# A change to a kernel

A Trainium2 kernel in Tile for eight cores. Each change is traced through the code before it is run; then its result is given, and at the end why.

## The inputs

From the reference program:

~~~python
D_MODEL = 1024
BATCH = 1
SEQ = 256
DEPTH = 2
CTX_LEN = 256
GRID_W = 64
ATTN_WIDTH = D_MODEL // 2
RWKV_WIDTH = D_MODEL - ATTN_WIDTH
ATTN_QK_DIM = 64
ATTN_V_DIM = 2 * ATTN_QK_DIM
ATTN_HEADS = ATTN_WIDTH // ATTN_V_DIM
ROPE_THETA = 10000.0
Q_BLOCK = 128
SUBLN_EPS = 1e-5
RWKV_HEAD = 64
RWKV_HEADS = RWKV_WIDTH // RWKV_HEAD
DECAY_LORA = 32
AAA_LORA = 32
MV_LORA = 32
GATE_LORA = 96
LNX_EPS = 64e-5
IN_SIZES = (ATTN_WIDTH, ATTN_WIDTH, ATTN_WIDTH,
            RWKV_WIDTH, RWKV_WIDTH, RWKV_WIDTH,
            2 * DECAY_LORA, 2 * AAA_LORA, GATE_LORA)
N_IN = sum(IN_SIZES)
D_FF = 2816
N_EXPERTS = 8
TOP_K = 2
D_FF_EXPERT = 3584
NORM_EPS = 1e-6
kernel_name = "hybrid_diffattn_rwkv7_moe_dit"
~~~

The reference program's inputs, by name, type and shape, before any split over the cores:

~~~text
x: bfloat16 [1, 256, 1024]
c: bfloat16 [1, 1024]
ctx: bfloat16 [1, 256, 1024]
c_ctx: bfloat16 [1024]
ada_w: bfloat16 [2, 1024, 6144]
ada_b: bfloat16 [2, 6144]
norm1_g: bfloat16 [2, 1024]
norm2_g: bfloat16 [2, 1024]
w_in: bfloat16 [2, 1024, 3296]
w_out: bfloat16 [2, 1024, 1024]
diff_lambda: bfloat16 [2, 4, 64]
subln_g: bfloat16 [2, 128]
rwkv_mu: bfloat16 [2, 3, 2, 512]
rwkv_w0: bfloat16 [2, 2, 512]
rwkv_w2: bfloat16 [2, 2, 32, 512]
rwkv_a0: bfloat16 [2, 2, 512]
rwkv_a2: bfloat16 [2, 2, 32, 512]
rwkv_v0: bfloat16 [1, 512]
rwkv_v1: bfloat16 [1, 512, 32]
rwkv_v2: bfloat16 [1, 32, 512]
rwkv_g2: bfloat16 [2, 96, 512]
rwkv_k_k: bfloat16 [2, 512]
rwkv_k_a: bfloat16 [2, 512]
rwkv_r_k: bfloat16 [2, 512]
lnx_w: bfloat16 [2, 512]
lnx_b: bfloat16 [2, 512]
ffn_w1: bfloat16 [1, 1024, 2816]
ffn_w3: bfloat16 [1, 1024, 2816]
ffn_w2: bfloat16 [1, 2816, 1024]
router_w: bfloat16 [1, 1024, 8]
exp_w1: bfloat16 [1, 8, 1024, 3584]
exp_w3: bfloat16 [1, 8, 1024, 3584]
exp_w2: bfloat16 [1, 8, 3584, 1024]
final_g: bfloat16 [1024]
~~~

## The kernel

This version passes the check below. Parts that the changes do not touch are left out, as marked.

~~~python
import contextlib
import math
import ml_dtypes
import numpy as np
import concourse.bass as bass
from concourse import mybir
BF = mybir.dt.bfloat16
HF = mybir.dt.float16
F32 = mybir.dt.float32
F32R = mybir.dt.float32r
I32 = mybir.dt.int32
A = mybir.AluOpType
F = mybir.ActivationFunctionType
AX = mybir.AxisListType
GROUPS = [list(range(8))]
KAPPA = -math.exp(-0.5)
HEADS8 = ("core_a", "core_b", "hbm")
def input_shard_spec():
    s = HEADS8
    return {
        "rwkv_w0": (None, None, s),
        "rwkv_w2": (None, None, None, s),
        "rwkv_a0": (None, None, s),
        "rwkv_a2": (None, None, None, s),
        "rwkv_v0": (None, s),
        "rwkv_v2": (None, None, s),
        "rwkv_g2": (None, None, s),
        "rwkv_k_k": (None, s),
        "rwkv_k_a": (None, s),
        "rwkv_r_k": (None, s),
        "lnx_w": (None, s),
        "lnx_b": (None, s),
        "ffn_w1": (None, None, s),
        "ffn_w3": (None, None, s),
        "ffn_w2": (None, s, None),
        "exp_w1": (None, s, None, None),
        "exp_w3": (None, s, None, None),
        "exp_w2": (None, s, None, None),
    }
def _tables():
    p = np.arange(128)
    P, Q = np.meshgrid(p, p, indexing="ij")
    chunk = (P // 64) == (Q // 64)
    blk = (P // 16) == (Q // 16)
    lt, le, gt, ge = P < Q, P <= Q, P > Q, P >= Q
    mfull = np.stack([np.stack([lt & chunk, le & chunk]), np.stack([gt & chunk, ge & chunk])])
    m16t = np.stack([lt & blk, gt & blk])
    m16 = np.stack([gt & blk, lt & blk])
    ml = np.stack([gt & chunk & ~blk, lt & chunk & ~blk])
    ident = np.eye(128)
    cen = np.concatenate([ident, ident - ((P // 64) == (Q // 64)) / 64.0], axis=1)
    rot = np.zeros((128, 128))
    for b in range(0, 128, 32):
# ... lines 54 to 56 left out
    tri = (P < Q).astype(float)
    iota = np.broadcast_to(np.arange(256), (128, 256))
    cols = [
        mfull.transpose(2, 0, 1, 3).reshape(128, 512),
# ... lines 61 to 64 left out
        tri,
        iota,
        cen,
    ]
    bft = np.concatenate([c.astype(np.float32) for c in cols], axis=1)
    inv = 10000.0 ** (-np.arange(0, 32, 2, dtype=np.float32) / 32)
    t = np.arange(256)
# ... lines 72 to 75 left out
    f32t = np.concatenate([np.tile(cos, (2, 1)), np.tile(sin, (2, 1))], axis=1)
    return bft.astype(ml_dtypes.bfloat16), f32t.astype(np.float32), ident.astype(ml_dtypes.bfloat16)
def kernel(tc, ins, outs):
    Kernel(tc, ins, outs).run()
class Kernel:
    def __init__(self, tc, ins, outs):
        self.tc, self.nc, self.ins, self.out = tc, tc.nc, ins, outs[0]
        self.n = 0
        self.stack = contextlib.ExitStack()
        self.tanhs, self.lnset, self.lnlast = [], None, None
    def T(self, pool, shape, dt, tag, bufs=None):
        self.n += 1
        key = (getattr(pool, "name", id(pool)), tag)
        kw = {} if bufs is None else {"bufs": bufs}
        return pool.tile(list(shape), dt, name=f"{tag}_{self.n}", tag=tag, **kw)
    def PS(self, tag, shape=(128, 512), dt=F32, bufs=None):
        bufs = {"n0": 3, "n1": 3}.get(tag, bufs)
        return self.T(self.psum, shape, dt, tag, bufs)
    def exchange(self, pairs, **kw):
        tc = self.tc
        with tc.collective(replica_groups=GROUPS, shared_outs=[o for o, _ in pairs], sems=len(pairs)) as cc:
            incs = [cc.remote_dma_broadcast_einops(o, i, remote_sem=s, **kw) for s, (o, i) in zip(cc.sems, pairs)]
            for s, inc, (o, _) in zip(cc.sems, incs, pairs):
                cc.wait_inc(s, inc, acquire=[o])
    def gather(self, *pairs):
        self.exchange(pairs, repeat="R p f -> S p R f")
    def a2a(self, *pairs):
        self.exchange(pairs, rearrange="R P S F -> S P R F")
    def warm(self, n, after, tag="pj"):
        ps = self.PS(tag)
        for j in range(n):
            i = self.nc.tensor.matmul(ps[:], lhsT=self.onesb[:], rhs=self.mfull, start=j == 0, stop=j == n - 1)
            if j == 0:
                self.nosync(i, *after)
    def nosync(self, later, *earlier):
        for e in earlier:
            if e is not None:
                self.after(later, e, sync=False)
    def logexp(self):
        i = self.nc.scalar.preload_act_table_set("natural_log_exp_and_others")
        self.nosync(i, *self.tanhs)
        self.tanhs = []
        self.lnset = i
    def tanh(self, out, in_, **kw):
        i = self.nc.scalar.activation(out=out, in_=in_, func=F.Tanh, **kw)
        self.tanhs.append(i)
        if self.lnlast is not None:
            self.nosync(i, self.lnlast)
        return i
    def rsqrt(self, out, in_, scale, eps):
        bias = 0.0 if eps is None else self.eps[eps][: out.shape[0], :]
        i = self.nc.scalar.activation(out=out, in_=in_, func=F.Ln, scale=scale, bias=bias)
        self.nosync(i, self.lnset)
        self.lnlast = self.nc.scalar.activation(out=out, in_=out, func=F.Exp, scale=-0.5)
    def run(self):
        tc = self.tc
        with tc.sbuf_pool(name="per", bufs=1) as per:
            self.per = per
            pscm = tc.psum_pool(name="ps", bufs=2)
            self.psum = pscm.__enter__()
            with tc.sbuf_pool(name="ffn", bufs=1) as self.ffnp:
                with tc.sbuf_pool(name="l0", bufs=1) as self.wp:
                    adap = tc.sbuf_pool(name="adap", bufs=1, side="right")
                    self.adap = adap.__enter__()
                    with tc.sbuf_pool(name="emb", bufs=1) as self.emb:
                        self.setup()
                    def between():
                        self.own_tokens()
                        yield
                        yield from self.setup2()
                        adap.__exit__(None, None, None)
                        self.wl1 = self.enter(tc.sbuf_pool(name="wl1", bufs=1, side="right"))
                        self.layer1_tiles()
                    with tc.sbuf_pool(name="o0", bufs=1) as op:
                        with tc.sbuf_pool(name="m0", bufs=1) as pool:
                            self.mixer(0, pool, op, between)
                        self.mixer_out(0, op)
                self.ewp = self.enter(tc.sbuf_pool(name="ewp", bufs=1, side="right"))
                self.layer0()
            with tc.sbuf_pool(name="o1", bufs=1) as op:
                with tc.sbuf_pool(name="m1", bufs=1, reuse_waits="tile") as pool:
                    H1 = self.norm_gather(pool, 1, 0, 64, "h1")
                    self.h = lambda k, s: H1[k // 4][:, :, k % 4, 32 * s : 32 * s + 32]
                    self.hall = lambda k: H1[k // 4][:, :, k % 4, :].rearrange("p r (s t) -> p s r t", s=2)
                    self.mixer(1, pool, op)
                with tc.sbuf_pool(name="moe", bufs=1, reuse_waits="tile") as self.mp:
                    self.moe_buffers()
                    self.mixer_out(1, op)
                    H3 = self.norm_gather(self.mp, 1, 1, 32, "h3")
                    pscm.__exit__(None, None, None)
                    with tc.psum_pool(name="mps", bufs=1, reuse_waits="tile") as self.psum:
                        self.moe(H3)
                    with tc.psum_pool(name="fps", bufs=1, reuse_waits="tile") as self.psum:
                        self.combine()
            self.stack.close()
    def enter(self, cm):
        return self.stack.enter_context(cm)
    def load(self, out, in_, after=None):
        i = self.nc.sync.dma_start(out=out, in_=in_)
        if after is not None:
            self.after(i, after)
        return i
    def after(self, later, earlier, sync=True):
        cls = mybir.DependencyClass.Sync if sync else mybir.DependencyClass.NoSync
        info = mybir.DependencyInfo(cls, mybir.DependencyReason.DATA)
        self.tc.add_manual_dep(later.ins, earlier.ins.name, info, reason="paced load")
    def setup(self):
        nc, ins, per, wp = self.nc, self.ins, self.per, self.wp
        T = self.T
# ... lines 185 to 191 left out
        idt = T(per, [128, 128], BF, "idt")
        self.idb = idt[:]
        raA = T(self.emb, [32, 128], BF, "raA")
        raB = T(self.emb, [38, 128], BF, "raB")
# ... lines 196 to 222 left out
        idf = T(per, [128, 128], F32, "idf")
        idh = T(per, [128, 128], HF, "idh")
        id2 = T(per, [128, 64], F32, "id2")
        w0 = T(per, [1, 2, 128], BF, "w0row")
# ... lines 227 to 229 left out
        for e in (1e-6, 1e-5, 64e-5):
            t = T(per, [128, 1], F32, f"eps{len(self.eps)}")
            v.memset(t[:], e)
            self.eps[e] = t
        v.memset(onesb[:], 1.0)
        v.tensor_copy(out=onesr[:], in_=onesb[:])
        v.tensor_copy(out=idh[:], in_=idt[:])
        v.tensor_copy(out=idf[:], in_=idt[:])
        for d in range(2):
            v.tensor_copy(out=id2[64 * d : 64 * d + 64, :], in_=idt[64 * d : 64 * d + 64, 64 * d : 64 * d + 64])
        self.onesr, self.onesb, self.idf, self.idh, self.id2 = onesr, onesb, idf[:], idh, id2[:]
        pc = T(per, [128, 166], F32, "pc")
        pa = self.PS("n0", (128, 32), BF)
# ... lines 243 to 248 left out
        th = T(per, [128, 2, 8], F32, "cth")
# ... lines 250 to 257 left out
        M = T(per, [128, 2, 6, 8, 2], F32, "M")
# ... lines 259 to 285 left out
        self.rotm, self.trim, self.iota = cb[:, 1280:1408], cb[:, 1408:1536], cb[:, 1536:1792]
# ... lines 287 to 316 left out
        nc.scalar.copy(out=ph[0:64, :], in_=pb[:, 0:19])
        nc.scalar.copy(out=ph[64:128, :], in_=pb[:, 0:19])
# ... lines 319 to 338 left out
    def diags(self, l, pool):
        nc, T, der, ph = self.nc, self.T, self.der, self.ph
        for j in (1, 2, 0):
            t = T(pool, [128, 3, 128], HF, f"mixd{l}{j}")
            c = 6 * l + 2 * j
            for i, co in enumerate((der[:, 3 * l + j : 3 * l + j + 1], ph[:, c : c + 1], ph[:, c + 1 : c + 2])):
                x = (nc.gpsimd if l else nc.vector).tensor_scalar(out=t[:, i, :], in0=self.idh[:], scalar1=co, scalar2=None, op0=A.mult)
                if l:
                    self.nosync(x, self.bhlast)
            self.mixd[l, j] = t
    def setup2(self):
        nc, ins, per, wp, T = self.nc, self.ins, self.per, self.wp, self.T
# ... lines 351 to 359 left out
        self.after(red, self.hlast, sync=False)
# ... lines 361 to 385 left out
        tp = self.PS("pj", (128, 512), BF)
        for q in range(4):
            nc.tensor.transpose(tp[:, q * 128 : q * 128 + 128], wvr[:, q * 128 : q * 128 + 128], self.idb)
        nc.scalar.copy(out=wvt[:].rearrange("p q n -> p (q n)"), in_=tp[:])
# ... lines 390 to 392 left out
        nc.scalar.copy(out=pay2[:, 20:68].bitcast(HF), in_=ep[:, 0:96])
# ... lines 394 to 415 left out
    def layer1_tiles(self):
        self.win.append(self.T(self.wl1, [128, 8, 800], BF, "win1"))
        self.wo.append(self.T(self.wl1, [128, 8, 1024], BF, "wo1"))
    def load_layer1(self, gate):
        self.load_win(self.wl1, 1, gate, gate, self.win[1])[1]()
    def load_wout1(self, gate):
        self.load(self.wo[1][:], self.ins["w_out"][1].rearrange("(k p) n -> p k n", p=128), gate)
    def expert_prefetch(self):
        self.ew = [self.ins[f"exp_w{i}"][0, 0] for i in (1, 3, 2)]
        self.wt = [self.T(self.ewp, [128, 4096], BF, f"ew{j}") for j in range(8)]
    def chunk_loads(self, lo, hi, gate):
        for j in range(lo, hi):
            self.chunk_load(j, j, gate)
    def moe_buffers(self):
        self.wt += [self.T(self.mp, [128, 4096], BF, f"ew{j}") for j in range(8, 12)]
    def chunk(self, j, slot):
        w = self.wt[slot][:]
        return w.rearrange("p (k n) -> p k n", k=4 if j % 3 == 2 else 8)
    def chunk_load(self, j, slot, gate=None):
        f, w = divmod(j, 3)
        src = self.ew[w]
        src = src[f * 512 : f * 512 + 512, :] if w == 2 else src[:, f * 512 : f * 512 + 512]
        self.load(self.chunk(j, slot), src.rearrange("(k p) n -> p k n", p=128), gate)
    def coef(self, l, which):
        nc = self.nc
        M, g = self.M, (self.g1, self.g2)[which]
        a = self.T(self.per, [128, 8, 2], F32, f"coef{l}{which}")
        nc.vector.tensor_scalar(out=a[:], in0=M[:, l, 3 * which + 1], scalar1=1.0, scalar2=None, op0=A.add)
        i = nc.vector.tensor_tensor(out=a[:], in0=a[:], in1=g[:, 8 * l : 8 * l + 8].unsqueeze(2).to_broadcast([128, 8, 2]), op=A.mult)
        self.AB[l, which] = (a, M[:, l, 3 * which])
        return i
    def modmm(self, sc, ada, t0, nt, dst):
        nc = self.nc
        ps = self.PS("pj")
        for j in range(nt):
            for k in range(8):
                nc.tensor.matmul(ps[:, 4 * j : 4 * j + 4], lhsT=ada[:, k, (t0 + j) * 128 : (t0 + j + 1) * 128], rhs=sc[:, k, :], start=k == 0, stop=k == 7)
        st = self.T(self.per, [128, 12, 4], F32, "mst", 2)
        nc.vector.tensor_copy(out=st[:, 0:nt, :].rearrange("p t c -> p (t c)"), in_=ps[:, 0 : 4 * nt])
        return nc.vector.tensor_tensor(out=dst.rearrange("p (t s) -> p t s", s=2), in0=st[:, 0:nt, 0:2], in1=st[:, 0:nt, 2:4], op=A.add)
    def load_win(self, pool, l, a1=None, a2=None, w=None):
        W = self.ins["w_in"][l].rearrange("(k p) n -> p k n", p=128)
        pid, half = self.pid, self.half
        w = w or self.T(pool, [128, 8, 800], BF, f"win{l}")
        G = W[:, :, 0:3072].rearrange("p k (g n) -> p k g n", n=512)
        self.load(w[:, :, 448:672], W[:, :, 3072:3296], a1)
        for dst, g in ((256, 4), (384, 5), (128, 3), (0, 0), (64, 1)):
            self.load(w[:, :, dst : dst + 64], G[:, :, g, bass.ds(pid * 64, 64)], a1 if g == 4 else a2)
        self.load(w[:, :, 672:800], W[:, :, bass.ds(half * 128 + 1024, 128)], a2)
        def rest():
            self.nc.gpsimd.tensor_copy(out=w[:, :, 320:384], in_=w[:, :, 256:320])
            self.nc.gpsimd.tensor_copy(out=w[:, :, 192:256], in_=w[:, :, 128:192])
        return w, rest
    def load_head_small(self, l):
        nc, ins, per, T = self.nc, self.ins, self.per, self.T
# ... lines 471 to 496 left out
        nc, wp, T = self.nc, self.wp, self.T
# ... lines 498 to 536 left out
    def own_tokens(self):
        nc, T, pid = self.nc, self.T, self.pid
        xown = self.xown
        X = T(self.per, [128, 8, 64], F32, "X")
        tp = self.PS("pj", (128, 8, 64), BF)
        for k in range(8):
            nc.tensor.transpose(tp[:, k, :], xown[:, k * 128 : k * 128 + 128], self.idb[0:64, 0:64])
        nc.scalar.copy(out=X[:], in_=tp[:])
        self.X = X
    def proj(self, l, c0, m, lo=0, halves=False, tag="pj"):
        nc = self.nc
        ps = self.PS(tag)
# ... lines 549 to 558 left out
    def proj2(self, l, c0):
        ps = self.PS("pj")
        w = self.win[l]
        for k in range(8):
            self.nc.tensor.matmul(ps[:], lhsT=w[:, k, c0 : c0 + 128], rhs=self.hall(k), start=k == 0, stop=k == 7)
            if k == 3:
                yield
        return ps
    def attn_proj(self, l, st):
        nc, wk, T = self.nc, self.sk, self.T
        v = nc.vector
        ps = yield from self.proj2(l, 0)
        if l == 0:
            nc.scalar.copy(out=st["qT"][:, 0:256], in_=ps[0:64, 0:256])
        nc.scalar.copy(out=st["kT"][:, 0:256], in_=ps[64:128, 0:256])
        qk = T(wk, [128, 256], HF, "qk")
        nc.scalar.copy(out=qk[:], in_=ps[:, 256:512])
# ... lines 576 to 586 left out
        nc.scalar.copy(out=vT[:], in_=vp[:])
        yield
        tp = self.PS("pj", (128, 512), HF)
        for i in range(4):
            nc.tensor.transpose(tp[:, i * 128 : i * 128 + 128], vT[:, i * 128 : i * 128 + 128], self.idh)
        nc.scalar.copy(out=st["V"][:], in_=tp[:])
        yield
    def attn(self, l, st, s, snd):
        nc, wk, T = self.nc, self.sk, self.T
# ... lines 596 to 623 left out
    def mix(self, pool, ps, l, j, lo=0, hi=512, tag="pj"):
        nc = self.nc
        x = self.T(pool, [128, 512], HF, "mx")
        nc.scalar.copy(out=x[:, lo:hi], in_=ps[:, lo:hi])
        o = self.PS(tag)
        d = self.mixd[l, j]
        nc.tensor.matmul(o[:, lo:hi], lhsT=d[:, 0, :], rhs=x[:, lo:hi], start=True, stop=False)
        for c in range(lo, hi, 256):
            nc.tensor.matmul(o[:, c + 1 : c + 256], lhsT=d[:, 1, :], rhs=x[:, c : c + 255], start=False, stop=False)
            nc.tensor.matmul(o[:, c : c + 255], lhsT=d[:, 2, :], rhs=x[:, c + 1 : c + 256], start=False, stop=c + 256 >= hi)
        return o
    def sigmoid(self, out, in_, bias=0.0):
        act = self.nc.scalar.activation
        i = act(out=out, in_=in_, func=F.Exp, scale=-1.0, bias=bias)
        self.nosync(i, self.lnset)
        act(out=out, in_=out, func=F.Ln, bias=1.0)
        self.lnlast = act(out=out, in_=out, func=F.Exp, scale=-1.0)
    def rwkv_prep(self, l, R):
        nc, wk, T = self.nc, self.wk, self.T
        v, ph, der = nc.vector, self.ph, self.der
        g = nc.gpsimd
        def W(tag, dt=F32, rows=128, n=512):
            return T(wk if tag in keep else self.pk, [rows, n], dt, tag, 1)
        keep = {"bT", "kT_", "bh", "kh", "ah", "kd", "At", "Rr", "e2"}
        mm = nc.tensor.matmul
# ... lines 649 to 694 left out
        self.lnlast = nc.scalar.activation(out=e2[:], in_=E[:], func=F.Exp, scale=KAPPA)
        PC = T(wk, [128, 8], F32, "PC")
# ... lines 697 to 710 left out
        nc.scalar.copy(out=ah[:], in_=At[:])
# ... lines 712 to 720 left out
    def rwkv_prep2(self, l, R):
        nc, wk, T, sk = self.nc, self.wk, self.T, self.sk
        v, g, ph, der = nc.vector, nc.gpsimd, self.ph, self.der
        mm = nc.tensor.matmul
# ... lines 725 to 754 left out
        VC = R["Vt"]
        tp = self.PS("pj")
        for i in range(2):
            mm(tp[:, i * 256 : i * 256 + 256], lhsT=vb[:, i * 128 : i * 128 + 128], rhs=self.cen, start=True, stop=True)
        nc.scalar.copy(out=VC[:].rearrange("p i c s k -> p (i c s k)"), in_=tp[:])
# ... lines 760 to 764 left out
        nc.scalar.copy(out=r[:, lo_:], in_=r2[:, lo_:])
# ... lines 766 to 774 left out
    def rwkv_seg(self, l, s, need_y, R):
        nc, wk, T = self.nc, self.sk, self.T
        v = nc.vector
        mm = nc.tensor.matmul
        AA = (R["At"], R["Rr"])
        tok = lambda i: slice(256 * s + 128 * i, 256 * s + 128 * i + 128)
        tag = f"n{s}"
        NB = lambda: self.PS(tag)
        na = 2 if need_y else 1
        hs = [slice(0, 64), slice(64, 128)]
        def inter(lhs, rhs, n):
            out = []
            for d in range(2):
                b = NB()
                for i in range(2):
                    mm(b[:, 256 * i : 256 * i + n], lhsT=lhs(hs[d], i), rhs=rhs(hs[d], i), start=True, stop=True)
                out.append(b[:].rearrange("p (i a t) -> p i a t", i=2, a=2))
            return out
        DT = T(wk, [128, 2, 2, 128], HF, "DT", 2)
# ... lines 794 to 801 left out
        def cross(a):
            out = []
            for d in range(2):
                b = NB()
                for j in range(2):
                    for i in range(2):
                        mm(b[:, 256 * j + 128 * i : 256 * j + 128 * i + 128], lhsT=key[j][hs[d], tok(i)], rhs=AA[a][hs[d], tok(i)], start=True, stop=True)
                out.append(b[:].rearrange("p (j i t) -> p j i t", j=2, i=2))
            return out
# ... lines 811 to 813 left out
        Y = T(wk, [128, 4, 128], HF, "Y1", 3)
# ... lines 815 to 825 left out
        def level(lev, Y, Pc, Pt):
# ... lines 827 to 829 left out
            NP = T(wk, [128, 4, 128], HF, "NP", 3)
            nc.scalar.copy(out=cat(NP), in_=ps[:])
            NT = None
            if lev < 2:
# ... lines 834 to 836 left out
                NT = T(wk, [128, 4, 128], HF, "NT", 3)
# ... lines 838 to 841 left out
            Z = T(wk, [128, 4, 128], HF, "Y1", 3)
# ... lines 843 to 848 left out
        tp = self.PS(tag, (128, 2, 384), HF)
# ... lines 850 to 853 left out
        BK = T(wk, [128, 2, 2, 128], HF, "BK", 2)
        nc.scalar.copy(out=Rt[:, :, :, 0, :].rearrange("p d i k -> p i d k"), in_=tp[:, :, 0:128].rearrange("p i (d k) -> p i d k", d=2))
        nc.scalar.copy(out=BK[:].rearrange("p i b k -> p i (b k)"), in_=tp[:, :, 128:384])
# ... lines 857 to 864 left out
        nc.scalar.copy(out=Rt[:, :, :, 1, :], in_=av[:, 0:256].rearrange("p (d i k) -> p d i k", d=2, i=2))
# ... lines 866 to 869 left out
        ps = NB()
# ... lines 871 to 874 left out
        M = T(wk, [128, 4, 128], HF, "Mm", 2)
        nc.scalar.copy(out=cat(M), in_=ps[:])
        ps = NB()
# ... lines 878 to 881 left out
        def step(x, add):
            ps = NB()
            if add is not None:
                mm(ps[:], lhsT=self.idh[:], rhs=cat(add), start=True, stop=False)
            for j in range(4):
                mm(ps[:, j * 128 : j * 128 + 128], lhsT=M[:, j, :], rhs=x[:, j, :], start=add is None, stop=add is None or j == 3)
            return ps
# ... lines 889 to 896 left out
        Z = T(wk, [128, 4, 128], HF, "NT", 3)
        nc.scalar.copy(out=cat(Z), in_=step(R2, None)[:])
        yield
        ps = step(Z, R2)
        WU = T(wk, [128, 2, 2, 2, 64], HF, "WU", 2)
        pw = ps[:].rearrange("p (d i a k) -> p d i a k", d=2, i=2, a=2)
        nc.scalar.copy(out=WU[:, 0].rearrange("p i d k -> p d i k"), in_=pw[:, :, :, 0, :])
# ... lines 904 to 917 left out
        base = 4 * s
# ... lines 919 to 948 left out
        nc.scalar.copy(out=Sc[0:64, b, :], in_=S[0:64, b, :])
        nc.vector.tensor_copy(out=Sc[64:128, b, :], in_=S[64:128, b, :][:, ::-1, :])
    def rwkv_out(self, l, R, snd):
        nc, wk, T = self.nc, self.sk, self.T
        v, g = nc.vector, nc.gpsimd
        mm = nc.tensor.matmul
# ... lines 955 to 957 left out
        gp = self.PS("n1")
        V = R["V"]
# ... lines 960 to 975 left out
        nc.scalar.copy(out=rk[:], in_=gp[:, 256 : 256 + n])
        ga = T(wk, [128, n, 64], F32, "yga")
        nc.scalar.copy(out=ga[:].rearrange("p q k -> p (q k)"), in_=gp[:, 0 : 64 * n])
        pre = T(wk, [128, n, 64], F32, "ypre")
        for s in segs:
# ... lines 981 to 988 left out
        yc = T(wk, [128, n, 64], F32, "yc")
        nc.scalar.activation(out=sq[:], in_=y3, func=F.Square)
        v.tensor_tensor(out=yc[:], in0=y3, in1=ga[:], op=A.mult)
        v.tensor_reduce(out=vs[:], in_=sq[:], axis=AX.X, op=A.add)
        self.rsqrt(vs[:], vs[:], 1.0 / 64, 64e-5)
        v.tensor_tensor(out=yc[:], in0=yc[:], in1=bc(vs[:]), op=A.mult)
# ... lines 995 to 998 left out
        tp = self.PS("n0", (128, 256), HF)
        for i in range(2):
            nc.tensor.transpose(tp[:, i * 128 : i * 128 + 128], ob[:, i].rearrange("p s k -> p (s k)"), self.idh)
        nc.scalar.copy(out=snd[:], in_=tp[:].rearrange("p (r t) -> p r t", t=32))
    def mixer(self, l, pool, op, between=None):
        nc, T, tc = self.nc, self.T, self.tc
# ... lines 1005 to 1009 left out
        R = {}
        with tc.sbuf_pool(name=f"pk{l}", bufs=1, reuse_waits="tile") as self.pk:
            self.rwkv_prep(l, R)
        def attn_all():
            yield from self.attn_proj(l, st)
            for s in range(l, 2):
                yield from self.attn(l, st, s, sa)
            self.a2a((ra[:], sa[:]))
            yield from self.wout_attn(l, op, ra, na)
        def seg(s):
            yield from self.rwkv_seg(l, s, s >= l, R)
            if s == 0:
                yield from self.rwkv_chain(0, 0, R)
        with tc.sbuf_pool(name=f"sk{l}", bufs=1, reuse_waits="tile") as self.sk:
            gens = [(0, seg(0)), (0, seg(1)), (0, self.rwkv_prep2(l, R)), (2, attn_all())]
            if between is not None:
                gens.append((6, between()))
            n = 0
            while gens:
                for x in list(gens):
                    if x[0] <= n and next(x[1], gens) is gens:
                        gens.remove(x)
                n += 1
# ... lines 1033 to 1035 left out
    def mixer_out(self, l, op):
        na = 64 if l == 0 else 32
        rr = self.T(op, [128, 8, 32], HF, "rrc")
        self.a2a((rr[:], self.sr[:]))
        self.wout_rwkv(l, op, rr, na)
    def wout_attn(self, l, pool, ra, na):
        nc, T = self.nc, self.T
# ... lines 1043 to 1046 left out
        sq = T(pool, [128, 4, na], BF, "osq")
        nc.scalar.activation(out=sq[:], in_=oT[:], func=F.Square)
        yield
        st = self.PS("pj")
# ... lines 1051 to 1056 left out
        ps = self.PS("pj")
# ... lines 1058 to 1061 left out
        for hf in range(2):
            self.resid(pool, l, 2, ps[:, 4 * na * hf : 4 * na * hf + 4 * na], na, hf)
    def wout_rwkv(self, l, pool, rr, na):
        nc, T = self.nc, self.T
# ... lines 1066 to 1072 left out
        if l:
            self.chunk_load(8, 8, x)
        w = self.wo[l]
        for hf in range(2):
# ... lines 1077 to 1081 left out
    def seg_bc(self, t, na, hf):
        t = t[:, 4 * hf : 4 * hf + 4, :]
        if na == 64:
            return t.unsqueeze(3).to_broadcast([128, 4, 2, 32])
        return t[:, :, 1:2].to_broadcast([128, 4, 32])
    def xview(self, t, na):
        if na == 64:
            return t.rearrange("p k (s t) -> p k s t", s=2)
        return t
    def xhalf(self, na, hf):
        return self.X[:, 4 * hf : 4 * hf + 4, 64 - na : 64]
    def resid(self, pool, l, typ, ps, na, hf):
        nc = self.nc
        t = self.T(pool, [128, 4, na], F32, "rsd", 2)
        X = self.xhalf(na, hf)
        psv = ps.rearrange("p (k t) -> p k t", k=4)
        nc.vector.tensor_tensor(out=self.xview(t[:], na), in0=self.xview(psv, na), in1=self.seg_bc(self.M[:, l, typ], na, hf), op=A.mult)
        nc.vector.tensor_tensor(out=X, in0=X, in1=t[:], op=A.add)
    def norm(self, pool, na, a, b, outs):
        nc, T = self.nc, self.T
        ps = self.PS("n0")
        xs = []
        for hf in range(2):
            X = self.xhalf(na, hf)
            sq = T(pool, [128, 4, na], BF, "nsq", 2)
            nc.scalar.activation(out=sq[:], in_=X, func=F.Square)
            x = T(pool, [128, 4, na], F32, "nxs", 2)
            nc.gpsimd.tensor_tensor(out=self.xview(x[:], na), in0=self.xview(X, na), in1=a(hf), op=A.mult)
            xs.append(x)
            for k in range(4):
                self.normmm = nc.tensor.matmul(ps[:, 0:na], lhsT=self.onesb[:], rhs=sq[:, k, :], start=hf == 0 and k == 0, stop=hf == 1 and k == 3)
        rb = T(pool, [128, na], F32, "nrb")
        self.rsqrt(rb[:], ps[:, 0:na], 1.0 / 1024, 1e-6)
        for hf in range(2):
            x = xs[hf]
            nc.vector.tensor_tensor(out=x[:] if b is not None else outs[hf], in0=x[:], in1=rb[:].unsqueeze(1).to_broadcast([128, 4, na]), op=A.mult)
            if b is not None:
                nc.vector.tensor_tensor(out=self.xview(outs[hf], na), in0=self.xview(x[:], na), in1=b(hf), op=A.add)
    def norm_mod(self, pool, l, which, na, outs):
        a, b = self.AB[l, which]
        self.norm(pool, na, lambda hf: self.seg_bc(a[:], na, hf), lambda hf: self.seg_bc(b, na, hf), outs)
    def norm_gather(self, pool, l, which, na, tag):
        h = [self.T(pool, [128, 4, na], HF, f"{tag}s{i}") for i in range(2)]
        H = [self.T(pool, [128, 8, 4, na], HF, f"{tag}g{i}") for i in range(2)]
        self.norm_mod(pool, l, which, na, [x[:] for x in h])
        self.warm(12, [self.normmm], "n1")
        self.gather(*((H[i][:].rearrange("p r k t -> p r (k t)"), h[i][:].rearrange("p k t -> p (k t)")) for i in range(2)))
        return H
    def layer0(self):
        nc, tc, T = self.nc, self.tc, self.T
        with tc.sbuf_pool(name="f0", bufs=1, reuse_waits="tile") as pool:
            H2 = self.norm_gather(pool, 0, 1, 64, "h2")
            f1, f3, f2 = self.ffn
            g = T(pool, [128, 3, 512], HF, "fg")
            for f in range(3):
# ... lines 1137 to 1141 left out
                if f == 0:
                    self.load_layer1(x)
                    self.expert_prefetch()
                th = T(pool, [128, 512], F32, "fth", 2)
                self.tanh(th[:m], pa[:m, :], scale=0.5)
                nc.vector.scalar_tensor_tensor(out=th[:m], in0=th[:m], scalar=1.0, in1=pa[:m, :], op0=A.add, op1=A.mult)
                nc.vector.scalar_tensor_tensor(out=g[:m, f, :], in0=th[:m], scalar=0.5, in1=pb[:m, :], op0=A.mult, op1=A.mult)
            self.logexp()
            snd = [T(pool, [128, 8, 4, 64], HF, f"fsnd{hf}") for hf in range(2)]
# ... lines 1151 to 1160 left out
            for hf in range(2):
                ps = self.PS("pj")
                for r in range(8):
                    x = nc.tensor.matmul(ps[:, 0:256], lhsT=self.idb, rhs=rcv[hf][:, r].rearrange("p d t -> p (d t)"), start=r == 0, stop=r == 7)
                self.resid(pool, 0, 5, ps[:, 0:256], 64, hf)
    def moe(self, H):
        tc, nc, T, mp = self.tc, self.nc, self.T, self.mp
        v = nc.vector
        mm = nc.tensor.matmul
        Hk = T(mp, [128, 8, 256], HF, "Hk")
        for i in range(2):
            v.tensor_copy(out=Hk[:, 4 * i : 4 * i + 4, :].rearrange("p k (r t) -> p r k t", r=8), in_=H[i][:])
        Hv = lambda t, k: Hk[:, k, 128 * t : 128 * t + 128]
        lp = self.PS("y2")
        for t in range(2):
            for k in range(8):
                mm(lp[:, 16 * t : 16 * t + 9], lhsT=Hv(t, k), rhs=self.rwt[:, k, :], start=k == 0, stop=k == 7)
        lg = T(mp, [128, 2, 9], F32, "lg")
        first = v.tensor_copy(out=lg[:], in_=lp[:, 0:32].rearrange("p (t e) -> p t e", t=2)[:, :, 0:9])
        for j in range(9, 12):
            self.chunk_load(j, j, first)
        htm = T(mp, [128, 2, 1024], HF, "htm")
        for t in range(2):
            tp = self.PS(f"y{t}", (128, 1024), HF)
            for k in range(8):
                nc.tensor.transpose(tp[:, k * 128 : k * 128 + 128], Hv(t, k), self.idh)
            nc.scalar.copy(out=htm[:, t, :], in_=tp[:])
        mx = T(mp, [128, 2, 8], F32, "mx")
        for t in range(2):
            v.max(out=mx[:, t, :], in_=lg[:, t, 0:8])
        sel = T(mp, [128, 2], F32, "sel")
        selb = T(mp, [128, 2], BF, "selb")
        v.tensor_tensor(out=sel[:], in0=lg[:, :, 8], in1=mx[:, :, 1], op=A.is_ge)
        v.tensor_copy(out=selb[:], in_=sel[:])
        pp = self.PS("y3")
        mm(pp[:, 0:1], lhsT=self.trim, rhs=selb[:, 0:1], start=True, stop=True)
        mm(pp[:, 1:2], lhsT=self.onesb[:], rhs=selb[:, 0:1], start=True, stop=False)
        mm(pp[:, 1:2], lhsT=self.trim, rhs=selb[:, 1:2], start=False, stop=True)
        mm(pp[:, 2:3], lhsT=self.onesb[:], rhs=selb[:, 0:1], start=True, stop=False)
        mm(pp[:, 2:3], lhsT=self.onesb[:], rhs=selb[:, 1:2], start=False, stop=True)
        pos = T(mp, [128, 2], F32, "pos")
        cnt = T(mp, [128, 1], I32, "cnt")
        v.tensor_copy(out=cnt[:], in_=pp[:, 2:3])
        v.tensor_copy(out=pos[:], in_=pp[:, 0:2])
        n = nc.values_load(cnt[0:1, 0:1], min_val=0, max_val=256)
        PM = T(mp, [128, 2, 256], HF, "PM")
        for t in range(2):
            v.tensor_scalar(out=PM[:, t, :], in0=self.iota, scalar1=pos[:, t : t + 1], scalar2=sel[:, t : t + 1], op0=A.is_equal, op1=A.mult)
        self.snd = [T(mp, [128, 8, 4, 32], BF, f"msnd{i}") for i in range(2)]
        with tc.If(n > 112) as cmp:
            self.experts(0, 192, htm, PM, lg, mx)
            with tc.If(n > 192):
                self.experts(192, 64, htm, PM, lg, mx, again=True)
        with cmp.Else():
            self.experts(0, 112, htm, PM, lg, mx)
    def gates(self, lg, mx, PM):
        nc, T, mp = self.nc, self.T, self.mp
        v = nc.vector
        ex = T(mp, [128, 2, 2], F32, "ex")
        v.tensor_tensor(out=ex[:, 0, :], in0=lg[:, :, 8], in1=mx[:, :, 0], op=A.subtract)
        v.tensor_tensor(out=ex[:, 1, :], in0=mx[:, :, 1], in1=mx[:, :, 0], op=A.subtract)
        e = nc.scalar.activation(out=ex[:], in_=ex[:], func=F.Exp)
        self.lnlast = e
        cb = T(mp, [128, 2], F32, "cmb")
        v.tensor_scalar(out=cb[:], in0=ex[:, 1, :], scalar1=1.0, scalar2=None, op0=A.add)
        v.reciprocal(out=cb[:], in_=cb[:])
        v.tensor_tensor(out=cb[:], in0=cb[:], in1=ex[:, 0, :], op=A.mult)
        PW = T(mp, [128, 2, 256], HF, "PW")
        for t in range(2):
            v.tensor_scalar(out=PW[:, t, :], in0=PM[:, t, :], scalar1=cb[:, t : t + 1], scalar2=None, op0=A.mult)
        return PW
    def experts(self, base, n, htm, PM, lg, mx, again=False):
        nc, T, mp = self.nc, self.T, self.mp
        v = nc.vector
        mm = nc.tensor.matmul
        blocks = [(o, min(128, n - o)) for o in range(0, n, 128)]
        per = 4 if n <= 128 else 2
        hs = T(mp, [128, 8, n], HF, f"hs{n}")
        for k0 in range(0, 8, per):
            gp = self.PS("g", bufs=4)
            for k in range(per):
                for t in range(2):
                    mm(gp[:, k * n : k * n + n], lhsT=htm[:, t, (k0 + k) * 128 : (k0 + k + 1) * 128], rhs=PM[:, t, base : base + n], start=t == 0, stop=t == 1)
            (nc.scalar.copy if k0 % (2 * per) else v.tensor_copy)(out=hs[:, k0 : k0 + per, :], in_=gp[:, 0 : per * n].rearrange("p (k t) -> p k t", k=per))
        PW = self.gates(lg, mx, PM)
        PT = []
        for b, (o, m) in enumerate(blocks):
            tp = self.PS(f"y{b}", (128, 256), HF)
            for t in range(2):
                nc.tensor.transpose(tp[:m, t * 128 : t * 128 + 128], PW[:, t, base + o : base + o + m], self.idh)
            pt = T(mp, [128, 256], HF, f"PT{b}")
            nc.scalar.copy(out=pt[:m], in_=tp[:m])
            PT.append(pt)
        y = [[self.PS(f"y{2 * b + hf}") for hf in range(2)] for b in range(len(blocks))]
        for f in range(7):
            slot = [(3 * f + i) % 12 for i in range(3)]
            if again:
                for i in range(3):
                    self.chunk_load(3 * f + i, slot[i])
            w1, w3, w2 = (self.chunk(3 * f + i, slot[i]) for i in range(3))
            for m0 in range(0, 4, per):
                pa, pb = self.PS("g", bufs=4), self.PS("g", bufs=4)
                for w, ps in ((w1, pa), (w3, pb)):
                    for m in range(per):
                        for k in range(8):
                            mm(ps[:, m * n : m * n + n], lhsT=w[:, k, (m0 + m) * 128 : (m0 + m + 1) * 128], rhs=hs[:, k, :], start=k == 0, stop=k == 7)
                th = T(mp, [128, 448], F32, "eth", 2)
                pn = per * n
                self.tanh(th[:, 0:pn], pa[:, 0:pn], scale=0.5)
                v.scalar_tensor_tensor(out=th[:, 0:pn], in0=th[:, 0:pn], scalar=1.0, in1=pa[:, 0:pn], op0=A.add, op1=A.mult)
                gb = T(mp, [128, 448], BF, "egb", 2)
                v.scalar_tensor_tensor(out=gb[:, 0:pn], in0=th[:, 0:pn], scalar=0.5, in1=pb[:, 0:pn], op0=A.mult, op1=A.mult)
                for m in range(per):
                    for b, (o, c) in enumerate(blocks):
                        for hf in range(2):
                            mm(y[b][hf][:c, :], lhsT=gb[:, m * n + o : m * n + o + c], rhs=w2[:, m0 + m, hf * 512 : hf * 512 + 512], start=f == 0 and m0 + m == 0, stop=f == 6 and m0 + m == 3)
            if not again:
                for j in range(12 + 3 * f, min(15 + 3 * f, 21)):
                    self.chunk_load(j, j - 12)
        ys = []
        for b, (o, c) in enumerate(blocks):
            t = T(mp, [128, 1024], BF, f"eys{b}")
            nc.scalar.copy(out=t[:c, 0:512], in_=y[b][0][:c, :])
            v.tensor_copy(out=t[:c, 512:1024], in_=y[b][1][:c, :])
            ys.append(t)
        for k in range(4):
            op = self.PS("g", bufs=4)
            for i in range(2):
                for b, (o, c) in enumerate(blocks):
                    mm(op[:, 256 * i : 256 * i + 256], lhsT=ys[b][:c, (2 * k + i) * 128 : (2 * k + i + 1) * 128], rhs=PT[b][:c], start=b == 0, stop=b == len(blocks) - 1)
            dst = self.snd[k // 2][:, :, 2 * (k % 2) : 2 * (k % 2) + 2, :]
            src = op[:].rearrange("p (k r t) -> p r k t", k=2, r=8)
            if again:
                for i in range(2):
                    v.tensor_tensor(out=dst[:, :, i], in0=src[:, :, i], in1=dst[:, :, i], op=A.add)
            else:
                (nc.scalar.copy if k % 2 else v.tensor_copy)(out=dst, in_=src)
    def combine(self):
        self.logexp()
        nc, T, tc, mp = self.nc, self.T, self.tc, self.mp
        mm = nc.tensor.matmul
        rcv = [T(mp, [128, 8, 4, 32], BF, f"mrcv{i}") for i in range(2)]
        flat = lambda x: x[:].rearrange("p r d t -> p r (d t)")
        self.a2a(*((flat(rcv[i]), flat(self.snd[i])) for i in range(2)))
        for hf in range(2):
            ps = self.PS(f"c{hf}")
            for r in range(8):
                mm(ps[:, 0:128], lhsT=self.idb, rhs=rcv[hf][:, r].rearrange("p d t -> p (d t)"), start=r == 0, stop=r == 7)
            self.resid(mp, 1, 5, ps[:, 0:128], 32, hf)
        fin = T(mp, [128, 8, 32], BF, "fin")
        gf = lambda hf: self.gf[:, 4 * hf : 4 * hf + 4].unsqueeze(2).to_broadcast([128, 4, 32])
        self.norm(mp, 32, gf, None, [fin[:, 0:4, :], fin[:, 4:8, :]])
        ot = T(mp, [32, 1024], BF, "ot")
        for hf in range(2):
            tp = self.PS(f"t{hf}", (32, 512), BF)
            for k in range(4):
                nc.tensor.transpose(tp[:, k * 128 : k * 128 + 128], fin[:, 4 * hf + k, :], self.idb)
            (nc.vector.tensor_copy if hf else nc.scalar.copy)(out=ot[:, 512 * hf : 512 * hf + 512], in_=tp[:])
        OT = [self.wt[i][0:32, :].rearrange("p (r d) -> p r d", r=8) for i in range(2)]
        self.gather(*((OT[i], ot[:, 512 * i : 512 * i + 512]) for i in range(2)))
        for i in range(2):
            nc.sync.dma_start(out=self.out[0].rearrange("(r p) d -> p r d", p=32)[:, :, 512 * i : 512 * i + 512], in_=OT[i])
~~~

## The check

Each version is built for the chip and then run in the instruction-level simulator with its race detector on. The run must end, and the outputs must be finite and agree with the reference within bounds. A version can fail by a data race, a semaphore race, a deadlock, NaN or inf, wrong values, a read of memory that it has not written, or a refusal by the build. The simulator fills memory that was never written with NaN and refuses most reads of bytes that still belong to an earlier tile. Tile gives a tile its slot at its first write; tiles of one tag take their slots in the order in which the code first writes them, while other ready work may be reordered; a deadlock over slots is found when the kernel is built.

## Change 1, to the kernel above

~~~diff
--- before.py
+++ after.py
@@ -12,6 +12,7 @@
 A = mybir.AluOpType
 F = mybir.ActivationFunctionType
 AX = mybir.AxisListType
+CAPS = (96, 112, 128, 144, 160, 176, 208, 256)
 GROUPS = [list(range(8))]
 KAPPA = -math.exp(-0.5)
 HEADS8 = ("core_a", "core_b", "hbm")
@@ -1199,20 +1200,33 @@
         mm(pp[:, 2:3], lhsT=self.onesb[:], rhs=selb[:, 0:1], start=True, stop=False)
         mm(pp[:, 2:3], lhsT=self.onesb[:], rhs=selb[:, 1:2], start=False, stop=True)
         pos = T(mp, [128, 2], F32, "pos")
-        cnt = T(mp, [128, 1], I32, "cnt")
-        v.tensor_copy(out=cnt[:], in_=pp[:, 2:3])
+        cnt = T(mp, [1, 1], I32, "cnt")
+        cmp = T(mp, [1, 8], F32, "cmp")
+        nf = T(mp, [1, 1], F32, "nf")
+        v.tensor_copy(out=nf[:], in_=pp[0:1, 2:3])
+        v.tensor_scalar(out=cmp[:, 0:5], in0=self.iota[0:1, 96:161:16], scalar1=nf[:], scalar2=None, op0=A.is_lt)
+        v.tensor_scalar(out=cmp[:, 5:7], in0=self.iota[0:1, 176:209:32], scalar1=nf[:], scalar2=None, op0=A.is_lt)
+        v.tensor_reduce(out=nf[:], in_=cmp[:, 0:7], axis=AX.X, op=A.add)
+        v.tensor_copy(out=cnt[:], in_=nf[:])
         v.tensor_copy(out=pos[:], in_=pp[:, 0:2])
-        n = nc.values_load(cnt[0:1, 0:1], min_val=0, max_val=256)
+        idx = nc.values_load(cnt[0:1, 0:1], min_val=0, max_val=len(CAPS) - 1)
+        tc.switch_hint({e: idx for e in mybir.ALL_ENGINES}, len(CAPS), "tokens")
         PM = T(mp, [128, 2, 256], HF, "PM")
         for t in range(2):
             v.tensor_scalar(out=PM[:, t, :], in0=self.iota, scalar1=pos[:, t : t + 1], scalar2=sel[:, t : t + 1], op0=A.is_equal, op1=A.mult)
         self.snd = [T(mp, [128, 8, 4, 32], BF, f"msnd{i}") for i in range(2)]
-        with tc.If(n > 112) as cmp:
-            self.experts(0, 192, htm, PM, lg, mx)
-            with tc.If(n > 192):
-                self.experts(192, 64, htm, PM, lg, mx, again=True)
-        with cmp.Else():
-            self.experts(0, 112, htm, PM, lg, mx)
+        hs = T(mp, [128, 8, 256], HF, "hs")
+        self.pick(htm, PM, hs, 0, 128)
+        for i in tc.Switch(idx, len(CAPS), hint="tokens"):
+            self.experts(CAPS[i], htm, PM, lg, mx, hs)
+    def pick(self, htm, PM, hs, o, n):
+        per = max(d for d in (1, 2, 4, 8) if d * n <= 512)
+        for j, k0 in enumerate(range(0, 8, per)):
+            gp = self.PS("g", bufs=4)
+            for k in range(per):
+                for t in range(2):
+                    self.nc.tensor.matmul(gp[:, k * n : k * n + n], lhsT=htm[:, t, (k0 + k) * 128 : (k0 + k + 1) * 128], rhs=PM[:, t, o : o + n], start=t == 0, stop=t == 1)
+            (self.nc.scalar.copy if j % 2 else self.nc.vector.tensor_copy)(out=hs[:, k0 : k0 + per, o : o + n], in_=gp[:, 0 : per * n].rearrange("p (k t) -> p k t", k=per))
     def gates(self, lg, mx, PM):
         nc, T, mp = self.nc, self.T, self.mp
         v = nc.vector
@@ -1229,72 +1243,78 @@
         for t in range(2):
             v.tensor_scalar(out=PW[:, t, :], in0=PM[:, t, :], scalar1=cb[:, t : t + 1], scalar2=None, op0=A.mult)
         return PW
-    def experts(self, base, n, htm, PM, lg, mx, again=False):
+    def experts(self, n, htm, PM, lg, mx, hs):
         nc, T, mp = self.nc, self.T, self.mp
         v = nc.vector
         mm = nc.tensor.matmul
         blocks = [(o, min(128, n - o)) for o in range(0, n, 128)]
         per = 4 if n <= 128 else 2
-        hs = T(mp, [128, 8, n], HF, f"hs{n}")
-        for k0 in range(0, 8, per):
-            gp = self.PS("g", bufs=4)
-            for k in range(per):
+        wide = n > 128
+        if wide:
+            self.pick(htm, PM, hs, 128, n - 128)
+        PT = []
+        def weights():
+            PW = self.gates(lg, mx, PM)
+            for b, (o, m) in enumerate(blocks):
+                tp = self.PS("g", (128, 256), HF, bufs=4)
                 for t in range(2):
-                    mm(gp[:, k * n : k * n + n], lhsT=htm[:, t, (k0 + k) * 128 : (k0 + k + 1) * 128], rhs=PM[:, t, base : base + n], start=t == 0, stop=t == 1)
-            (nc.scalar.copy if k0 % (2 * per) else v.tensor_copy)(out=hs[:, k0 : k0 + per, :], in_=gp[:, 0 : per * n].rearrange("p (k t) -> p k t", k=per))
-        PW = self.gates(lg, mx, PM)
-        PT = []
-        for b, (o, m) in enumerate(blocks):
-            tp = self.PS(f"y{b}", (128, 256), HF)
-            for t in range(2):
-                nc.tensor.transpose(tp[:m, t * 128 : t * 128 + 128], PW[:, t, base + o : base + o + m], self.idh)
-            pt = T(mp, [128, 256], HF, f"PT{b}")
-            nc.scalar.copy(out=pt[:m], in_=tp[:m])
-            PT.append(pt)
-        y = [[self.PS(f"y{2 * b + hf}") for hf in range(2)] for b in range(len(blocks))]
+                    nc.tensor.transpose(tp[:m, t * 128 : t * 128 + 128], PW[:, t, o : o + m], self.idh)
+                pt = T(mp, [128, 256], HF, f"PT{b}")
+                nc.scalar.copy(out=pt[:m], in_=tp[:m])
+                PT.append(pt)
+        dper = 512 // n
+        y = [self.PS(f"y{j}") for j in range(-(-8 // dper) if wide else 2)]
         for f in range(7):
-            slot = [(3 * f + i) % 12 for i in range(3)]
-            if again:
-                for i in range(3):
-                    self.chunk_load(3 * f + i, slot[i])
-            w1, w3, w2 = (self.chunk(3 * f + i, slot[i]) for i in range(3))
+            w1, w3, w2 = (self.chunk(3 * f + i, (3 * f + i) % 12) for i in range(3))
             for m0 in range(0, 4, per):
                 pa, pb = self.PS("g", bufs=4), self.PS("g", bufs=4)
                 for w, ps in ((w1, pa), (w3, pb)):
                     for m in range(per):
                         for k in range(8):
-                            mm(ps[:, m * n : m * n + n], lhsT=w[:, k, (m0 + m) * 128 : (m0 + m + 1) * 128], rhs=hs[:, k, :], start=k == 0, stop=k == 7)
-                th = T(mp, [128, 448], F32, "eth", 2)
+                            mm(ps[:, m * n : m * n + n], lhsT=w[:, k, (m0 + m) * 128 : (m0 + m + 1) * 128], rhs=hs[:, k, 0:n], start=k == 0, stop=k == 7)
+                th = T(mp, [128, 512], F32, "eth", 2)
                 pn = per * n
                 self.tanh(th[:, 0:pn], pa[:, 0:pn], scale=0.5)
                 v.scalar_tensor_tensor(out=th[:, 0:pn], in0=th[:, 0:pn], scalar=1.0, in1=pa[:, 0:pn], op0=A.add, op1=A.mult)
-                gb = T(mp, [128, 448], BF, "egb", 2)
+                gb = T(mp, [128, 512], BF, "egb", 2)
                 v.scalar_tensor_tensor(out=gb[:, 0:pn], in0=th[:, 0:pn], scalar=0.5, in1=pb[:, 0:pn], op0=A.mult, op1=A.mult)
                 for m in range(per):
-                    for b, (o, c) in enumerate(blocks):
+                    start, stop = f == 0 and m0 + m == 0, f == 6 and m0 + m == 3
+                    g = gb[:, m * n : m * n + n]
+                    if wide:
+                        for d in range(8):
+                            o = d % dper * n
+                            mm(y[d // dper][:, o : o + n], lhsT=w2[:, m0 + m, d * 128 : d * 128 + 128], rhs=g, start=start, stop=stop)
+                    else:
                         for hf in range(2):
-                            mm(y[b][hf][:c, :], lhsT=gb[:, m * n + o : m * n + o + c], rhs=w2[:, m0 + m, hf * 512 : hf * 512 + 512], start=f == 0 and m0 + m == 0, stop=f == 6 and m0 + m == 3)
-            if not again:
-                for j in range(12 + 3 * f, min(15 + 3 * f, 21)):
-                    self.chunk_load(j, j - 12)
-        ys = []
-        for b, (o, c) in enumerate(blocks):
-            t = T(mp, [128, 1024], BF, f"eys{b}")
-            nc.scalar.copy(out=t[:c, 0:512], in_=y[b][0][:c, :])
-            v.tensor_copy(out=t[:c, 512:1024], in_=y[b][1][:c, :])
-            ys.append(t)
+                            mm(y[hf][:n, :], lhsT=g, rhs=w2[:, m0 + m, hf * 512 : hf * 512 + 512], start=start, stop=stop)
+            if f == 0:
+                weights()
+            for j in range(12 + 3 * f, min(15 + 3 * f, 21)):
+                self.chunk_load(j, j - 12)
+        cp = [nc.scalar.copy, v.tensor_copy]
+        ys = [T(mp, [128, 1024], BF, f"eys{b}") for b in range(len(blocks))]
+        if wide:
+            yt = T(mp, [128, 8, 256], BF, "yt")
+            for j, t in enumerate(y):
+                e = min(8, dper * j + dper)
+                cp[j % 2](out=yt[:, dper * j : e, 0:n], in_=t[:, 0 : (e - dper * j) * n].rearrange("p (d t) -> p d t", t=n))
+            for b, (o, c) in enumerate(blocks):
+                tp = self.PS("g", (128, 1024), BF, bufs=4)
+                for d in range(8):
+                    nc.tensor.transpose(tp[:c, d * 128 : d * 128 + 128], yt[:, d, o : o + c], self.idb)
+                for hf in range(2):
+                    cp[hf](out=ys[b][:c, 512 * hf : 512 * hf + 512], in_=tp[:c, 512 * hf : 512 * hf + 512])
+        else:
+            for hf in range(2):
+                cp[hf](out=ys[0][:n, 512 * hf : 512 * hf + 512], in_=y[hf][:n, :])
         for k in range(4):
             op = self.PS("g", bufs=4)
             for i in range(2):
                 for b, (o, c) in enumerate(blocks):
                     mm(op[:, 256 * i : 256 * i + 256], lhsT=ys[b][:c, (2 * k + i) * 128 : (2 * k + i + 1) * 128], rhs=PT[b][:c], start=b == 0, stop=b == len(blocks) - 1)
             dst = self.snd[k // 2][:, :, 2 * (k % 2) : 2 * (k % 2) + 2, :]
-            src = op[:].rearrange("p (k r t) -> p r k t", k=2, r=8)
-            if again:
-                for i in range(2):
-                    v.tensor_tensor(out=dst[:, :, i], in0=src[:, :, i], in1=dst[:, :, i], op=A.add)
-            else:
-                (nc.scalar.copy if k % 2 else v.tensor_copy)(out=dst, in_=src)
+            cp[1 - k % 2](out=dst, in_=op[:].rearrange("p (k r t) -> p r k t", k=2, r=8))
     def combine(self):
         self.logexp()
         nc, T, tc, mp = self.nc, self.T, self.tc, self.mp
~~~

### Trace

1. The diff, in order.
   - `CAPS` lists eight capacities.
   - `moe`: `cnt` becomes [1,1]; `cmp` and `nf` are new; two comparisons and a reduction form an index. `values_load` now reads an index from 0 to 7, and `switch_hint` is added.
   - `moe`: the `If`/`Else` goes. `hs` becomes one [128,8,256] tile, filled by the new `pick` (tag `g`), and `tc.Switch` traces `experts` eight times.
   - `experts`: `base` and `again` go. `weights()` runs after the first `f`, with its transposes on tag `g`.
   - `experts`: for n > 128 the second product is transposed, so tiles `y0`..`y3` hold several output blocks side by side. `yt` is new, and `eth` and `egb` widen to 512.
   - The output copies lose the add branch.

2. Does the index choose a capacity that is large enough? `self.iota[0:1, 96:161:16]` gives 96, 112, 128, 144, 160, and `176:209:32` gives 176, 208. These seven are the first seven entries of `CAPS`. Each comparison gives 1 where capacity < count.
   - Count 96 gives 0, so 96. Count 97 gives 1, so 112. Count 150 gives 4 (96, 112, 128, 144), so 160. Count 209 gives 7, so 256.
   - Columns 0:5 and 5:7 of `cmp` are written before `cmp[:, 0:7]` is read. `nf` is written from `pp[0:1, 2:3]`, read as a scalar twice, then rewritten by the reduction; Tile orders those accesses.
   - The operands are one-partition SBUF tiles plus one PSUM input on VectorE, all legal. The index closes.

3. Is every column of `hs` that is read also written? `pick(htm, PM, hs, 0, 128)` has `per` = 4: trips k0 = 0 and 4, each 4·128 = 512 fp32, one bank, writing columns 0:128.
   - Inside a wide case, `pick(..., 128, n - 128)` writes 128:n. For n = 144 the width is 16, `per` = 8, 128 columns used. For 208 it is 80, `per` = 4, 320 columns. For 256 it is 128, `per` = 4, 512 columns.
   - The reader takes `hs[:, k, 0:n]`. For n = 96 or 112 it takes less than was written. Nothing unwritten is read.

4. Do the PSUM banks fit? Tag `g` has four slots and `y0`..`y3` one each: eight banks. For n = 144 or 160, `dper` = 3 and there are ceil(8/3) = 3 tiles. For 176, 208 and 256, `dper` = 2 and there are 4. The largest extents are 3·160 = 480 and 2·256 = 512 columns. The transpose tile [128,1024] BF is 2048 bytes, one bank. The eight slots hold.

5. Can the later `weights()` deadlock on `g`? At f = 0, `pa` and `pb` take slots and are released after the tanh and the two VectorE operations. Only then does code order reach the transposes on `g`, whose reader `nc.scalar.copy(out=pt[:m], in_=tp[:m])` needs `PW` alone. `PW` comes from `lg`, `mx` and `PM`, all written before the switch. `PT` is first read by the final products, after all seven trips. No cycle appears.

6. Do the widened tiles cover their uses? `pn` is 4·128 = 512 at n = 128 and 2·256 = 512 at n = 256; `eth` and `egb` have 512 columns. At n = 144 the evacuation of `y` gives blocks 0:3, 3:6 and 6:8, with 432, 432 and 288 columns, so `yt` is complete over 0:n. Its transposes read BF, write BF, and use `idb`. The second block has c = 16 partitions at n = 144, matching `ys[1][:16]` and `PT[1][:16]`.

7. Does the space grow much? `hs112`, `hs192` and `hs64` held 1792 + 3072 + 1024 = 5888 bytes per partition. Now `hs` and `yt` hold 8192, and `eth` and `egb` add 512 + 256. Growth is about 3 KiB; the total cannot be formed from the printed lines.

8. Are accumulation groups that share a bank kept apart? First the sequential ones. In `pa`, the eight `k` products of one `m` finish before the next `m` starts. In `op`, each `i` finishes first. Their later starts touch only finished data.

   In the narrow branch, `y[hf][:n, :]` has one group per bank. Its only start is at f = 0, m0 + m = 0, followed by 27 products without start. It closes.

   The wide branch is different. The loop order is f, m0, m, then `for d in range(8)`, so all groups of a bank are open at once from f = 0 to f = 6.
   - The line is `mm(y[d // dper][:, o : o + n], ..., start=start, stop=stop)`, with `start = f == 0 and m0 + m == 0` for every `d`.
   - Take n = 144. At f = 0, m = 0, d = 0 starts columns 0:144 of `y0`. Then d = 1 starts 144:288 of the same bank, and d = 2 starts 288:432.
   - The Trainium skill's PSUM page says that a start clears the written-bits of the whole 2 KiB bank over the quadrants written, and leaves the data. The output covers 128 partitions, so all four quadrants are cleared.
   - After d = 2, the bits of 0:144 and 144:288 are clear and only those of 288:432 are set.
   - At m = 1, d = 0 runs without start onto clear bits. It overwrites, and the m = 0 product is lost. The same happens for d = 1; d = 2 adds correctly.
   - From f = 0, m0 = 2 to the last trip f = 6, m = 3, bits are set and everything adds.

   TensorE issues in program order and its writes land in that order, by the same page, so this does not depend on scheduling. For 144 and 160, blocks 0, 1, 3, 4 and 6 each lose the first 128 of 3584 hidden rows. For 176 to 256, blocks 0, 2, 4 and 6 lose them. Block 7 is last in its bank and keeps its sum.

9. Does this leave NaN or trip a memory check? Every column is written by the start and overwritten by finite data, so the result is finite and written. The page also says that no error is raised.

10. Is a wide case reached? It needs an expert with more than 128 of 256 tokens on some core. The mean is 256·2/8 = 64, and the drawn values are not printed. The modulation shift is the same for all tokens of a segment, which favours uneven routing, and five of the eight capacities lie above 128. This is likely, not certain.

11. Do the remaining edges hold? The first `tanh` of a later case takes an edge from `self.lnlast`, which the preceding traced case set in `gates`. That edge is NoSync. How the builder treats it between sibling cases is not shown, nor are the internals of `Switch` and `switch_hint`; nothing printed shows a failure there.

12. Weighing: the one fault traced is step 8, deterministic in every case above 128 tokens and silent in every narrower one. One of 28 contributions is missing from four or five of eight output blocks of a crowded expert. These products reach the output through `snd`, `combine` and the residual. The forecast is finite but wrong output, with the chance of passing resting on no expert exceeding 128 tokens.

Verdict before the run: it gives wrong values (chance of passing: 14 in 100).

### Result

The version deadlocked.

~~~text
concourse.bass_interp.DeadlockException: Deadlock detected!
Core 0, ins I-2763, BassTileSwitchBlock from kernel.py::1220 deadlocked waiting for instruction I-2848, InstActivation from kernel.py::1236 to start in instruction I-2763
Core 0, ins I-2763, BassTileSwitchBlock from kernel.py::1220 deadlocked waiting for instruction I-7319, InstActivation from kernel.py::1236 to start in instruction I-2763
Core 0, ins I-8936, BassTilePoolBoundary (release boundary of pool mps) from kernel.py::167 deadlocked waiting for instruction I-5176, InstMatmult from kernel.py::1274 to complete in instruction I-8936
Core 0, ins I-8936, BassTilePoolBoundary (release boundary of pool mps) from kernel.py::167 deadlocked waiting for instruction I-6938, InstMatmult from kernel.py::1274 to complete in instruction I-8936
~~~

## Trying a fix

The Switch block I-2763 (line 1220) waits for an activation inside itself, I-2848 at line 1236, to start; the third and fourth lines are pool `mps` waiting for matmuls of line 1274. Line 1236 is the Exp of `gates`, which becomes `self.lnlast`. The change moved `gates` behind the first trip's `tanh`. So that `tanh` in each later case takes its NoSync edge from the preceding case's Exp, in an arm that does not run with it; the edge falls on the block itself. I-7319 is likely a later pair. Formerly `gates` preceded every `tanh` of its arm. Each arm must start from the `lnlast` held before the Switch; restoring it keeps the late `weights()`. The bank starts of step 8 are a separate printed fault, mended too.

~~~diff
--- before.py
+++ after.py
@@ -1218,5 +1218,7 @@
         hs = T(mp, [128, 8, 256], HF, "hs")
         self.pick(htm, PM, hs, 0, 128)
+        last = self.lnlast
         for i in tc.Switch(idx, len(CAPS), hint="tokens"):
+            self.lnlast = last
             self.experts(CAPS[i], htm, PM, lg, mx, hs)
     def pick(self, htm, PM, hs, o, n):
@@ -1285,5 +1287,5 @@
                         for d in range(8):
                             o = d % dper * n
-                            mm(y[d // dper][:, o : o + n], lhsT=w2[:, m0 + m, d * 128 : d * 128 + 128], rhs=g, start=start, stop=stop)
+                            mm(y[d // dper][:, o : o + n], lhsT=w2[:, m0 + m, d * 128 : d * 128 + 128], rhs=g, start=start and o == 0, stop=stop and (d == 7 or d % dper == dper - 1))
                     else:
                         for hf in range(2):
~~~

Every first `tanh` of a case now depends on one Exp before the Switch, as case 0 already did, so no edge joins two arms. In wide cases one start clears each bank; the other blocks' first products find clear bits and overwrite, then all add. No tile or byte is added. The risks are a further fault hidden behind the deadlock, in the Switch or the wide evacuation, and the simulator's handling of the shared group. A pass is likely. Chance of passing: 80 in 100.

The patched version passed the check.

The run confirms that the patched version builds and gives accepted outputs; it was not run on a chip. Restoring `self.lnlast` cures the deadlock and keeps the change whole: each arm's later Tanhs still follow that arm's Exp. It adds no order between arms. The second hunk was not tested alone, and the result does not show whether any arm above 128 tokens ran, so it is not proven.

## Why change 1 failed

The rule that decides the case: an ordering edge traced inside a switch arm has to start in that same arm or before the switch. An edge from a sibling arm becomes a wait of the whole switch for an instruction in itself. The message does not name the edge; the rule is read from it together with the repair. Before the change, `PW = self.gates(lg, mx, PM)` stood ahead of the f loop, so each `experts` call refreshed `self.lnlast` in its own arm before any Tanh.

On a chip. The build stops while the instructions are being ordered, so no program exists and nothing reaches a chip.

The trace in hindsight. Step 11 reached the place and let it go. It said "The first `tanh` of a later case takes an edge from `self.lnlast`, which the preceding traced case set in `gates`", then closed on "nothing printed shows a failure there". It said that the builder's treatment of the edge was not shown and then counted the edge as harmless, though `after` records it as an ordering dependency. In a wide case the second Tanh, also traced before that case's own Exp, takes the same edge. Step 12 then rested the forecast on step 8 alone, so the verdict of wrong values named the wrong failure. Step 5's "No cycle appears" followed only `g` slots and data.

Step 8's arithmetic recounts correctly: five blocks at 144 and 160, four at 176 to 256. The patched version gives each bank one start, which answers it by the PSUM rule that the step quotes. No run is shown to have entered a wide arm. The old starts could not come first: the build ended earlier.

To carry over. When a change moves work inside branches that are traced one after another, follow each Python attribute that holds an instruction for ordering edges. Check that every user in every arm gets one from its own arm or from before the switch, never from a sibling.
